# A change to a kernel

A Trainium2 kernel in Tile. Each change is traced through the code before it is run; then its result is given, and at the end why.

## The inputs

From the reference program:

~~~python
D_MODEL = 1024
BATCH = 1
SEQ = 1024
DEPTH = 1
MEM_LEN = 256
GLA_HEADS = 4
GLA_DK = 64
GLA_DV = 128
GLA_RANK = 16
GLA_TAU = 16.0
GLA_CHUNK = 64
GLA_QK = GLA_HEADS * GLA_DK
GLA_V = GLA_HEADS * GLA_DV
FOX_HEADS = 4
FOX_HD = 128
FOX_W = FOX_HEADS * FOX_HD
FOX_BLOCK = 128
MEM_HEADS = 4
MEM_HD = 128
MEM_W = MEM_HEADS * MEM_HD
N_BRANCH = 3
BRANCH_W = 512
D_FF = -(-8 * D_MODEL // (3 * 256)) * 256
EPS = 1e-6
IN_SIZES = (GLA_QK, GLA_QK, GLA_V, GLA_V, GLA_RANK,
            FOX_W, FOX_W, FOX_W, FOX_HEADS,
            MEM_W,
            N_BRANCH * D_MODEL)
IN_WIDTH = sum(IN_SIZES)
IN_OFFSETS = tuple(int(o) for o in np.cumsum(IN_SIZES)[:-1])
kernel_name = "hybrid_gla_fox_mem_parallel_trunk"
_drawn_inputs = setup_inputs
def setup_inputs(seed: int = 0) -> dict:
    key = jax.random.key(seed)
    ks = jax.random.split(key, 24)
    L, D = DEPTH, D_MODEL
    def nrm(k, shape, scale):
        return jax.random.normal(k, shape, jnp.float32) * scale
    def gain(k, shape):
        return 1.0 + 0.02 * jax.random.normal(k, shape, jnp.float32)
    return {
        "x": nrm(ks[0], (BATCH, SEQ, D), 1.0),
        "mem": nrm(ks[1], (BATCH, MEM_LEN, D), 1.0),
        "g_mix": gain(ks[2], (L, D)),
        "w_in": nrm(ks[3], (L, D, IN_WIDTH), D ** -0.5),
        "w_gla_a2": nrm(ks[4], (L, GLA_RANK, GLA_QK), GLA_RANK ** -0.5),
        "b_gla_a": nrm(ks[5], (L, GLA_QK), 0.1),
        "g_gla_out": gain(ks[6], (L, GLA_V)),
        "b_fox_f": nrm(ks[7], (L, FOX_HEADS), 0.1),
        "g_fox_q": gain(ks[8], (L, FOX_HD)),
        "g_fox_k": gain(ks[9], (L, FOX_HD)),
        "g_mem": gain(ks[10], (L, D)),
        "w_mem_kv": nrm(ks[11], (L, D, 2 * MEM_W), D ** -0.5),
        "g_mem_q": gain(ks[12], (L, MEM_HD)),
        "g_mem_k": gain(ks[13], (L, MEM_HD)),
        "b_gate": nrm(ks[14], (L, N_BRANCH * D), 0.1),
        "w_branch": nrm(ks[15], (L, N_BRANCH, BRANCH_W, D), BRANCH_W ** -0.5),
        "w_out": nrm(ks[16], (L, D, D), D ** -0.5),
        "g_ffn": gain(ks[17], (L, D)),
        "w_ffn_gate": nrm(ks[18], (L, D, D_FF), D ** -0.5),
        "w_ffn_up": nrm(ks[19], (L, D, D_FF), D ** -0.5),
        "w_ffn_down": nrm(ks[20], (L, D_FF, D), D_FF ** -0.5),
    }
def setup_inputs(seed=0):
    import zlib
    import numpy as np
    out = dict(_drawn_inputs(seed))
    spreads = {}
    factors = {'g_mix': 3.068,
     'b_gla_a': 3.701,
     'g_gla_out': 8.0,
     'b_fox_f': 5.207,
     'g_fox_q': 8.0,
     'g_fox_k': 8.0,
     'g_mem': 8.0,
     'g_mem_q': 8.0,
     'g_mem_k': 8.0,
     'b_gate': 3.035,
     'g_ffn': 11.713}
    for name, (base, spread) in spreads.items():
        noise = np.random.default_rng([zlib.crc32(name.encode()), seed]).standard_normal(out[name].shape)
        drawn = base * np.exp(spread * noise) if base else spread * noise
        out[name] = __import__('jax').numpy.asarray(drawn.astype(out[name].dtype))
    for name, factor in factors.items():
        out[name] = (out[name] * factor).astype(out[name].dtype)
    return out
~~~

## The kernel

This version passes the check below. Parts that the changes do not touch are left out, as marked.

~~~python
from contextlib import ExitStack
import concourse.bass as bass
import concourse.tile as tile
from concourse import mybir
F32 = mybir.dt.float32
F32R = mybir.dt.float32r
AF = mybir.ActivationFunctionType
ALU = mybir.AluOpType
PSUM = bass.MemoryType.PSUM
DRAM = bass.MemoryType.DRAM
P = 128
S = 1024
D = 1024
KT = 8
M = 256
DFF = 2816
NF = DFF // P
EPS = 1e-6
H2 = (slice(0, 512), slice(512, 1024))
NP = NF // 2
# ... lines 21 to 27 left out
class Lanes:
    def __init__(self):
        self.t, self.lanes, self.n = 0.0, [], 0
    def add(self, gen, rank, filler=False):
        self.n += 1
        self.lanes.append([(filler, rank, self.n), gen, 0.0, None])
        self.lanes.sort(key=lambda x: x[0])
    def run(self, fillers=False):
        while any(fillers or not x[0][0] for x in self.lanes):
# ... lines 37 to 39 left out
            go = [x for x in self.lanes if x[3] is None]
# ... lines 41 to 55 left out
def trunk(tc, xT, memT, wT, wmkv, wmq0, wmq1, wgv, wfox, a2, par, cst, wbr, wout, wfg, wfu, wfd, outT):
    nc = tc.nc
    root = ExitStack()
# ... lines 59 to 61 left out
    cp = pool(root, "const")
# ... lines 63 to 67 left out
    ident = cs[:, 0:P]
    tri = cs[:, P:2 * P]
    after = cs[:, 3 * P:]
    ones = cp.tile([P, P], F32, name="ones")
    mhalf = cp.tile([P, 1], F32, name="mhalf")
    rc = cp.tile([P, KT], F32, name="rc")
    def rsqrt_(out, x, n, inv):
        nc.vector.tensor_scalar(out, x, inv, EPS, ALU.mult, ALU.add)
        nc.gpsimd.tensor_tensor(out, out, mhalf.broadcast_to([P, n]), ALU.pow)
    def row_factors(ssqs, bank, rcol, rb, dg):
        ps = bank()
# ... lines 79 to 87 left out
        for sl in H2:
# ... lines 89 to 101 left out
    hl = [hp_.tile([P, S], F32R, name=f"hl{k}") for k in range(KT)]
# ... lines 103 to 107 left out
    factors = []
# ... lines 109 to 111 left out
        raw = ts_.tile([P, S], F32, tag="raw", bufs=2, name="raw")
        hi = ts_.tile([P, S], F32R, tag="whi", bufs=2, name="whi")
        lo = ts_.tile([P, S], F32R, tag="wlo", bufs=2, name="wlo")
# ... lines 115 to 118 left out
    def t_mm(ps, hi, lo, k, sl, kw=None):
        kw = k if kw is None else kw
        ks = slice(kw * P, (kw + 1) * P)
# ... lines 122 to 144 left out
        raw = tm_.tile([P, 768], F32, tag="raw", bufs=2, name="raw")
        hi = tm_.tile([P, 768], F32R, tag="whi", bufs=5, name="whi")
        lo = tm_.tile([P, 768], F32R, tag="wlo", bufs=5, name="wlo")
# ... lines 148 to 151 left out
    def strip_lane(src, evac):
        w = [tm_load(src[:, sl], 512) for sl in H2]
        pst = [bank("pm", 2), bank("pm", 2)]
# ... lines 155 to 163 left out
        for h, sl in enumerate(H2):
            evac(h, sl, pst[h])
        yield 0, LAG["strip"]
    def mem_group(src, evac):
        pst = [bank("pm", 2), bank("pm", 2)]
# ... lines 169 to 181 left out
    def group_lane(src, n, nm, evac, gate=None):
# ... lines 183 to 196 left out
        nc.scalar.activation(hi, ps, AF.Copy, scale=g)
# ... lines 198 to 213 left out
    ssq = [sp.tile([P, S], F32, name="ssq"), ts_.tile([P, S], F32, tag="gz", bufs=1, name="ssq_b")]
# ... lines 215 to 218 left out
    def w0_load(pl, src, n, *tags):
        raw, hi, lo = (pl.tile([P, n], t, tag=tag, bufs=b, name="w0") for t, tag, b in tags)
        def part(a, b, c):
            nc.sync.dma_start(raw[:, a:b], src[:, c + a:c + b])
            nc.vector.tensor_copy(hi[:, a:b], raw[:, a:b])
            nc.vector.tensor_tensor(lo[:, a:b], raw[:, a:b], hi[:, a:b].bitcast(F32), ALU.subtract)
# ... lines 225 to 229 left out
    for k in range(KT):
        xr = sp.tile([P, S], F32, tag="xr", bufs=5, name="xr")
        g = pr[:, C_GMIX + k:C_GMIX + k + 1]
        for sl in H2 if k == 0 else (slice(0, S),):
# ... lines 234 to 247 left out
        sq = sp.tile([P, S], F32, tag="sq", bufs=2, name="sq") if k > 1 else ssq[k]
# ... lines 249 to 256 left out
    z0 = [sp.tile([P, S], F32, tag="sq", bufs=2, name="z0") for j in range(2)]
    for j in range(2):
        for h, sl in enumerate(H2):
# ... lines 260 to 263 left out
        yield from row_factors(ssq[:1], lambda: bank("at", 3), rc, rbc, sp.tile([P, S], F32, tag="xr", bufs=5, name="diag"))
# ... lines 265 to 273 left out
    def mem_lane():
        for q in range(2):
# ... lines 276 to 280 left out
            sq = sp.tile([P, 4, M], F32, tag="xr", bufs=5, name="msq")
# ... lines 282 to 285 left out
        ps = bank("at", 3)
# ... lines 287 to 289 left out
        ready = []
# ... lines 291 to 318 left out
    lanes.add(gate_lane(range(2, 24)), 9, filler=True)
# ... lines 320 to 358 left out
    def cross_lane(units):
        for h, u in units:
            yield lambda: qT[h, u // 2][2] if (h, u // 2) in qT else None
            qa, qb, _ = qT[h, u // 2]
# ... lines 363 to 404 left out
        yield from group_lane(wmq1, M, KT, mq_evac(1), gate=lambda m: 0 if crossed[0] >= (3 if m < 4 else 7) else None)
# ... lines 406 to 420 left out
    at = [gp.tile([P, 512], F32, name=f"at{i}") for i in range(2)]
# ... lines 422 to 433 left out
    def gla_pair(pair):
# ... lines 435 to 437 left out
        for sl in H2:
# ... lines 439 to 442 left out
        nc.scalar.activation(e, e, AF.Exp, scale=-1.0)
# ... lines 444 to 446 left out
        for sl in H2:
            nc.vector.tensor_tensor_scan(cum[:, sl], smask, z[:, sl], 0.0, ALU.mult, ALU.add)
        last = chunks(cum)[:, :, 63:64]
# ... lines 450 to 456 left out
        gate = [gp.tile([P, S], F32, tag="gate", bufs=2, name="gate") for h in range(2)]
# ... lines 458 to 467 left out
        nc.scalar.activation(eb, eb, AF.Exp, scale=1.0 / 16)
        nc.vector.tensor_tensor(ko, kk, eb, ALU.mult)
        ec = gp.tile([P, S], F32, tag="gt", bufs=3, name="ec")
        nc.scalar.activation(ec, cum, AF.Exp, scale=-1.0 / 16)
        nc.vector.tensor_tensor(kk, kk, ec, ALU.mult)
        ea = gp.tile([P, S], F32, tag="gt", bufs=3, name="ea")
        nc.scalar.activation(ea, cum, AF.Exp, scale=1.0 / 16)
# ... lines 475 to 498 left out
        for hf in range(2):
# ... lines 500 to 547 left out
            def out_norm(hf=hf, osb=osb, oss=oss):
# ... lines 549 to 552 left out
                for h in range(2):
                    yield lambda h=h: 0 if len(gated) > h else None
                    ps = bank("at", 3)
                    for t in range(4):
                        nc.tensor.transpose(ps[:, t * P:(t + 1) * P], osb[:, h, t, :], ident)
                    gsl = gate[h][:, H2[hf]]
                    hd = pair * 2 + h
                    nc.vector.scalar_tensor_tensor(gsl, ps, gs[:, hd:hd + 1], gsl, ALU.mult, ALU.mult)
                    nc.sync.dma_start(y_d[hd][:, H2[hf]], gsl)
                    yield 430, LAG["bank"]
                ends.append(lanes.t)
            lanes.add(out_norm(), 0)
        yield lambda: 0 if len(ends) == 2 else None
    def forget_lane():
        z, e = (gp.tile([P, KT, 4], F32, name=f"lf{i}") for i in range(2))
        nc.vector.tensor_tensor(z, gf[:, :, 16:20], pr[:, C_BF:C_BF + 4].unsqueeze(1).broadcast_to([P, KT, 4]), ALU.add)
        nc.scalar.activation(e, z, AF.Abs)
        nc.scalar.activation(e, e, AF.Exp, scale=-1.0)
# ... lines 571 to 574 left out
        nc.vector.scalar_tensor_tensor(z, z, 0.0, e, ALU.min, ALU.subtract)
        nc.vector.tensor_copy(lf, z.unsqueeze(1).broadcast_to([P, 4, KT, 4]))
# ... lines 577 to 581 left out
        ps = bank("at", 3)
        nc.tensor.matmul(ps[:, :P], after, fl(lf), start=True, stop=False)
        nc.tensor.matmul(ps[:, :P], ones, fl(later), start=False, stop=True)
        rs = gp.tile([P, 2 * P], F32, name="rs")
        nc.scalar.copy(rs[:, :P], ps[:, :P])
        yield 430, 1500
        ps = bank("at", 3)
        nc.tensor.transpose(ps[:, :P], rs[:, :P], ident)
        nc.scalar.copy(rs[:, P:], ps[:, :P])
# ... lines 591 to 595 left out
    G.close()
    F = ExitStack()
    fp = pool(F, "fox", side="right")
    identr = fp.tile([P, P], F32R, name="identr")
    negr = fp.tile([P, P], F32R, name="negr")
    nc.gpsimd.tensor_copy(identr, ident)
# ... lines 602 to 604 left out
    def fox_evac(h):
        now, out = {}, qkv[h]
        def evac(m, ps):
            t = m % 4
            if t == 0:
                now["raw"] = fp.tile([P, 4, M], F32, tag="qk", bufs=2, name="qk")
                now["ss"] = fp.tile([P, 8], F32, tag="ss", bufs=2, name="ss")
                out["v"].append((fp.tile([P, 4, P], F32R, tag="vh", bufs=3, name="vh"),
# ... lines 613 to 615 left out
            nc.scalar.activation(raw[:, t, :], ps[:, :M], AF.Copy, scale=r)
# ... lines 617 to 619 left out
            if t == 3:
                def queries_keys():
                    rsqrt_(ss, ss, 8, 1.0 / P)
                    rv = raw.rearrange("p t (h c) -> p (t h) c", c=P)
                    nc.vector.tensor_tensor(rv, rv, ss.unsqueeze(2).broadcast_to([P, 8, P]), ALU.mult)
                    yield 0, LAG["fox_q"]
                    for w, (nm, g, bufs) in enumerate((("q", gs[:, 4:5], 2), ("k", pr[:, C_FK:C_FK + 1], 3))):
                        ps2 = bank("at", 3)
                        for i in range(4):
                            nc.tensor.transpose(ps2[:, i * P:(i + 1) * P], raw[:, i, w * P:(w + 1) * P], ident)
# ... lines 630 to 632 left out
                        out[nm].append((a, b, lanes.t + LAG["split"]))
# ... lines 634 to 636 left out
    def fox_proj_lane():
        for h in range(4):
            def gate(m, h=h):
                if m % 4:
                    return 0
                return 0 if done[0] >= (4 * h - 2 if m == 0 else 4 * h) else None
            yield from group_lane(wfox[h], 384, KT, fox_evac(h), gate=gate)
    def fox_lane():
        tail = None
        for h in range(4):
            for j in range(4):
# ... lines 648 to 651 left out
                nc.sync.dma_start(R[:, :W].rearrange("p (t k) -> p t k", k=P), r_d[j:j + 1, :2 * j + 2, h, :].broadcast_to([P, 2 * j + 2, P]))
                nc.gpsimd.tensor_tensor(R[:, W - P:W], R[:, W - P:W], cs[:, 2 * P:3 * P], ALU.add)
                pp = []
                for t in range(2):
# ... lines 656 to 662 left out
                    for c in range(nch):
                        n = min(512, w - c * 512)
                        ka, kb = kvq["k"][c][:2]
                        ps = bank("at", 3)
# ... lines 667 to 671 left out
                        cc = slice(c * 512, c * 512 + n)
                        nc.vector.tensor_tensor_reduce(sc[:, cc], ps[:, :n], R[:, cc], 1.0,
                                                       -3.0e38 if c == 0 else mx[:, c - 1:c], ALU.add, ALU.max, mx[:, c:c + 1])
                        yield 3 * max(n, 256) / 2.4 + 54, 0
                    nc.vector.tensor_scalar(mx[:, 2:3], mx[:, nch - 1:nch], -1.0, None, ALU.mult)
                    nc.scalar.activation(sc[:, :w], sc[:, :w], AF.Exp, bias=mx[:, 2:3], accum_out=sm)
                    nc.vector.reciprocal(sm, sm)
                    nc.vector.tensor_scalar(sc[:, :w], sc[:, :w], sm, None, ALU.mult)
                    pp.append(sc)
# ... lines 681 to 686 left out
                for kp in range(j + 2):
                    if kp <= j:
                        pt = bank("at", 3)
                        n = 512 if kp < j else 384
                        for kb in range(2):
                            for t in range(2):
                                if kp == j and kb == 1 and t == 0:
                                    continue
                                c = kb * M + t * P if n == 512 or kb == 0 else M
                                ks = (2 * kp + kb) * P
                                nc.tensor.transpose(pt[:, c:c + P], pp[t][:, ks:ks + P], ident)
                        a = fp.tile([P, 512], F32R, tag="pa", bufs=2, name="pa")
                        b = fp.tile([P, 512], F32R, tag="pb", bufs=2, name="pb")
                        nc.scalar.copy(a[:, :n], pt[:, :n])
                        nc.vector.tensor_tensor(b[:, :n], pt[:, :n], a[:, :n].bitcast(F32), ALU.subtract)
                        def pv(h=h, j=j, kp=kp, n=n, a=a, b=b, o=o, v=kvq["v"]):
                            for kb in range(2):
                                va, vb = (x[:, (2 * kp + kb) % 4, :] for x in v[(2 * kp + kb) // 4])
                                sl = slice(kb * M, min(n, kb * M + M))
# ... lines 706 to 709 left out
                            if kp == j:
                                y = fp.tile([P, M], F32, tag="y", bufs=2, name="y")
                                nc.scalar.copy(y, o)
                                nc.sync.dma_start(y_d[4 + h][:, j * M:(j + 1) * M], y)
                        wait.append((pv, lanes.t + 428 + LAG["fox_pt"]))
# ... lines 715 to 730 left out
    F.close()
    TM.close()
    lanes.run(True)
    def load_split(pl, src, n, tag, rb, hb, lb=None):
        raw = pl.tile([P, n], F32, tag=tag + "r", bufs=rb, name="raw")
        nc.sync.dma_start(raw, src)
        hi = pl.tile([P, n], F32R, tag=tag + "h", bufs=hb, name="hi")
        lo = pl.tile([P, n], F32R, tag=tag + "l", bufs=lb or hb, name="lo")
        nc.scalar.copy(hi, raw)
        nc.vector.tensor_tensor(lo, raw, hi.bitcast(F32), ALU.subtract)
        return hi, lo
    def mm3(pst, hi, lo, xs, first, last, more=False):
        for ps, (a, _) in zip(pst, xs):
            nc.tensor.matmul(ps, hi, a, start=first, stop=False, skip_group_check=more)
        for ps, (_, b) in zip(pst, xs):
            nc.tensor.matmul(ps, hi, b, start=False, stop=False, skip_group_check=more)
        for ps, (a, _) in zip(pst, xs):
# ... lines 748 to 758 stand in the diff
        raw = yp.tile([P, S], F32, tag="yr", bufs=2, name="raw")
        nc.sync.dma_start(raw, src)
        y_n[0] += 1
        if y_n[0] % 5 == 0:
            return split(fifth(), fifth(), raw)
        return split(yp.tile([P, S], F32R, tag="yh", bufs=4, name="hi"), yp.tile([P, S], F32R, tag="yl", bufs=4, name="lo"),
                     raw)
    def split(hi, lo, raw):
        nc.scalar.copy(hi, raw)
        nc.vector.tensor_tensor(lo, raw, hi.bitcast(F32), ALU.subtract)
        return hi, lo
# ... lines 770 to 783 stand in the diff
            for jj in range(4):
# ... lines 785 to 791 stand in the diff
                    for k in range(4):
                        c = (j2 * 4 + k) * P
                        mm3(pst, hi[:, c:c + P], lo[:, c:c + P], [(ys[k][0][:, s], ys[k][1][:, s]) for s in H2],
# ... lines 795 to 879 stand in the diff
            if first:
                self.at = {"A11": (*first, 0), "A12": (*first, 512)}
        def load(self):
            self.ra, self.rb = w4(), w4()
            nc.sync.dma_start(self.ra, self.src[:, 0:S])
            nc.sync.dma_start(self.rb, self.src[:, S:2 * S])
        def a(self):
# ... lines 887 to 943 stand in the diff
        banks = {}
        for i, (bk, an, bn) in enumerate(SEQ):
            first = bk not in banks
            if first:
                banks[bk] = bank8()
            ps = banks[bk]
            for k in range(nk):
                (ah, al), (bh, bl) = A(an, k), B(bn, k)
                mm3([ps], ah, al, [(bh, bl)], first and k == 0, k == nk - 1, not first)
                if k == nk - 1:
                    reads[i](ps)
                yield
    hB = lambda name, k: hops[name, k]
    class Pair:
# ... lines 958 to 963 stand in the diff
                nc.scalar.copy(t[i][l], ps)
            return read
        def plus(self, t, i, l, then):
            def read(ps):
                add(t[i][l], ps, t[i][l])
                then(i, l)
            return read
        def reads(self, t, then, last):
            return [self.keep(t, 0, 0), self.plus(t, 0, 0, then), self.keep(t, 0, 1), self.keep(t, 1, 1),
# ... lines 973 to 991 stand in the diff
            sub(t4, b21, t2)
            for i, t in enumerate((b11, b21, t2, t1, t3, b22, t4)):
                nc.gpsimd.dma_start(act_d[p][i], t)
    class Sums:
        def __init__(self, p):
            self.p, ta, tb = p, w4(), w4()
            self.t = [t[:, s] for t in (ta, tb) for s in H2]
            for o in range(4):
                nc.sync.dma_start(self.t[o].rearrange("p (j c) -> p j c", c=P),
                                  wfd[:, p, :, o, :].rearrange("j p c -> p j c"))
        def make(self):
            a11, a12, a22, a21 = self.t
            add(a22, a21, a22)
            sub(a21, a11, a21)
            sub(a11, a22, a11)
            sub(a12, a12, a11)
            for o, t in enumerate((a11, a22, a21, a12)):
                nc.gpsimd.dma_start(sum_d[self.p][:, :, o, :].rearrange("j p c -> p j c"),
                                    t.rearrange("p (j c) -> p j c", c=P))
    ORDER = ("B11", "B21", "T2", "T1", "T3", "B22", "T4")
    acc = [[None, None] for j in range(KT)]
# ... lines 1013 to 1062 stand in the diff
            ops[x] = split(hi, lo, lo.bitcast(F32))
        del raw[:k]
# ... lines 1065 to 1155 stand in the diff
                              wfd[jj, p0:p0 + n, :, 0:2, :].rearrange("n p o c -> p n o c"))
            for w in range(2):
                for q in range(n):
                    nc.sync.dma_start(self.raws[1 + w][:, q, :].rearrange("p (o c) -> p o c", c=P),
                                      sum_d[p0 + q][jj, :, 2 * w:2 * w + 2, :])
            nc.sync.dma_start(self.raws[3], wfd[jj, p0:p0 + n, :, 2, :].rearrange("n p c -> p n c"))
# ... lines 1162 to 1168 stand in the diff
                    "A22": (3, 0)}[name]
            return tuple(t[:, k, o:o + P] for t in self.hl[w])
    steps = [(b, jj, sum(DOWN[:b]), n) for b, n in enumerate(DOWN) for jj in range(4)]
    share = lambda i, n: 7 * n * (i + 1) // 11 - 7 * n * i // 11
    da = tc.manual_schedule(engines={mybir.EngineType.DVE, mybir.EngineType.Activation})
    da.__enter__()
    pairs += [Pair() for p in range(2, NP)]
    strip = [g0, u0, g1] + [Strip(w[p]) for p in range(1, NP) for w in (wfg, wfu)][1:]
    strip[3].load()
    for n in range(2, 2 * NP):
        p, up = n // 2, n % 2
        end = n == 2 * NP - 1
        q = q2 if n == 2 else pairs[p].up(strip[n].get) if up else pairs[p].gate(strip[n].get)
        nxt = None if end else strip[n + 1]
        if end:
# ... lines 1184 to 1193 stand in the diff
                sums.make()
            if i == 0 and up and p == 4:
                sums = Sums(0)
            if i == 3 and up and p == 4:
                sums.make()
            if end:
                left(name, 4)
                if i in (2, 4, 5, 6):
                    wts.part()
                if i > 1:
                    part(share(i - 2, DOWN[0]))
            else:
                if i == 2:
                    nxt.a()
                if i == 4:
                    nxt.b()
                if i == 5:
                    nxt.c_sums()
                    nxt.d()
                if i == 6:
                    nxt.c()
# ... lines 1215 to 1220 stand in the diff
        wts = Weights(*steps[s_ + 1][1:]) if s_ + 1 < len(steps) else None
        j1, j2 = jj, jj + 4
        if b == 1:
            xs = {j: w4() for j in (j1, j2)}
            for j, x in xs.items():
                for h, sl in enumerate(H2):
                    nc.sync.dma_start(x[:, sl], x_d[j][h])
        if jj == 1 and not end:
            need(p0 + n, DOWN[b + 1])
        def into(j, h, done):
            def read(ps):
                if acc[j][h] is None:
                    acc[j][h] = cell("acc")
                    nc.scalar.copy(acc[j][h], ps)
                    return
                t = acc[j][h]
                add(t, ps, t)
                if done and end:
                    nc.sync.dma_start(outT[j][:, H2[h]], t)
            return read
        q = products(w.get, lambda name, k: ops[name, p0 + k], n,
                     [into(j1, 0, False), into(j1, 0, True), into(j1, 1, False), into(j2, 1, False),
                      into(j2, 1, True), into(j1, 1, True), into(j2, 0, True)])
        for i, (_, _, name) in enumerate(SEQ):
            go(q, n)
            if jj == 0 and i < 6:
                part(share(5 + i, n))
            if jj == 3 and not end:
                left(name, n)
            if s_ == 1 and i == 1:
                pairs[NP - 1].store(NP - 1)
            if b == 1 and i in (3, 5):
                j = j1 if i == 3 else j2
                for h, sl in enumerate(H2):
                    add(acc[j][h], acc[j][h], xs[j][:, sl])
            if wts and i in (2, 4, 5, 6):
                wts.part()
            if i > 1 and jj == 3 and not end:
                part(share(i - 2, DOWN[b + 1]))
        go(q)
    da.__exit__(None, None, None)
    pe.__exit__(None, None, None)
    root.close()
def kernel(**inputs):
# ... lines 1265 to 1268 left out
    cc = np.ascontiguousarray
    def strips(w):
        k, n = w.shape[0] // P, w.shape[1] // P
        return cc(w.reshape(k, P, n, P).transpose(2, 1, 0, 3)).reshape(n, P, k * P)
    def group(w):
        return cc(w.reshape(4, 2, P, w.shape[1]).transpose(0, 2, 1, 3)).reshape(4, P, 2 * w.shape[1])
    def pairs(w):
        n = w.shape[1] // 256
        return cc(w.reshape(2, 4, P, n, 2, P).transpose(3, 2, 4, 0, 1, 5)).reshape(n, P, 2 * S)
    cols = lambda v: cc(v.reshape(-1, P).T)
# ... lines 1279 to 1282 left out
    sl = lambda v, i, n=P: v[:, i * n:(i + 1) * n]
# ... lines 1284 to 1287 left out
    cst[:, 2 * P:3 * P] = np.where(idx[None, :] > idx[:, None], -1e30, 0.0)
# ... lines 1289 to 1293 left out
    ins = {
        "xT": cc(a["x"][0].T).reshape(KT, P, S),
        "memT": cc(a["mem"][0].T.reshape(2, 4, P, M).transpose(0, 2, 1, 3)),
        "wT": np.concatenate([strips(np.concatenate([sl(gq, p), sl(gk, p), sl(gg, 2 * p), sl(gg, 2 * p + 1)], axis=1))
                              for p in range(2)] + [strips(bg)]),
        "wmkv": np.stack([group(sl(a["w_mem_kv"][0], g, M)) for g in (0, 2, 1, 3)]),
        "wmq0": group(np.concatenate([mq[:, :M], ga1, ff], axis=1)),
        "wmq1": group(mq[:, M:]),
        "wgv": np.stack([group(sl(gv, p, M)) for p in range(2)]),
        "wfox": np.stack([group(np.concatenate([sl(fq, h), sl(fk, h), sl(fv, h)], axis=1)) for h in range(4)]),
# ... lines 1304 to 1311 stand in the diff
                  .transpose(3, 1, 2, 0, 4)),
    }
    nc = bacc.Bacc("TRN2", target_bir_lowering=False, num_devices=1)
    aps = [nc.dram_tensor(f"in_{n}", v.shape, mybir.dt.from_np(v.dtype), kind="ExternalInput").ap()
           for n, v in ins.items()]
    aps.append(nc.dram_tensor("outT", (KT, P, S), F32, kind="ExternalOutput").ap())
    with tile.TileContext(nc, schedule_with_timeline_sim=True) as tc:
        trunk(tc, *aps)
    r = run_bass_kernel_spmd(nc, [{f"in_{n}": v for n, v in ins.items()}], core_ids=[0])
    return cc(r.results[0]["outT"].reshape(D, S).T).reshape(1, S, D)
~~~

## The check

Each version is built for the chip and then run in the instruction-level simulator with its race detector on. The run must end, and the outputs must be finite and agree with the reference within bounds. A version can fail by a data race, a semaphore race, a deadlock, NaN or inf, wrong values, a read of memory that it has not written, or a refusal by the build. The simulator fills memory that was never written with NaN and refuses most reads of bytes that still belong to an earlier tile. Tile gives a tile its slot at its first write; tiles of one tag take their slots in the order in which the code first writes them, while other ready work may be reordered; a deadlock over slots is found when the kernel is built. The race detector takes semaphore waits and drains, with what follows from them, as order. Queue order serves between TensorE's matmuls and transposes, except in the row-tile case below; on another engine it does not order a compute instruction's write after an earlier compute instruction's read, whatever the distance. It also counts as data races, when nothing orders them, two engines on one PSUM bank and 32-partition quadrant, reads included; two matmuls from different row tiles of one tiling mode into one bank and quadrant; and two Pool instructions in which different Q7 cores both read or both write the same 16 partitions, the cores being counted from each operand's start partition. A wait on an engine's compute instruction covers its earlier compute instructions. Most reads of SBUF or PSUM bytes last written under another tensor's name are refused, padding included.

## Change 1, to the kernel above

~~~diff
--- before.py
+++ after.py
@@ -748,11 +748,15 @@
             nc.tensor.matmul(ps, lo, a, start=False, stop=last, skip_group_check=more)
     A.close()
     ap_ = pool(root, "acc", side="right")
+    fp_ = pool(root, "factors", side="right")
+    rb = fp_.tile([P, S], F32, name="rb")
+    nc.gpsimd.memset(rb, 0.0)
     Y = ExitStack()
     wp = pool(Y, "wstage", side="right")
     load_w = lambda src: load_split(wp, src, S, "w", 2, 2)
     yp = pool(Y, "y", side="right")
     y5 = pool(Y, "y5", side="right")
+    wx = pool(Y, "w_first", side="right")
     fifth = lambda: y5.tile([P, S], F32R, tag="fifth", bufs=2, name="fifth")
     y_n = [0]
     def load_y(src):
@@ -770,14 +774,25 @@
     ps8 = pool(root, "ps8", space=PSUM)
     bank8 = lambda: ps8.tile([P, 512], F32, tag="ps", bufs=8, name="ps")
     xp = pool(root, "weights")
-    four = lambda tag, dt=F32R: xp.tile([P, S], dt, tag=tag, bufs=2, name=tag)
-    two = lambda tag, dt=F32R, name=None: xp.tile([P, 512], dt, tag=tag, bufs=2, name=name or tag)
-    cell = lambda name: ap_.tile([P, 512], F32, tag="cell", bufs=18, name=name)
-    acc = [[cell("acc") for h in range(2)] for k in range(KT)]
-    BM = ExitStack()
-    mp = pool(BM, "merged")
-    mgh = [mp.tile([P, S], F32R, name=f"mgh{k}") for k in range(KT)]
-    mgl = [mp.tile([P, S], F32R, name=f"mgl{k}") for k in range(KT)]
+    one = lambda pl, tag, dt=F32R, n=1, w=S: pl.tile([P, w], dt, tag=tag, bufs=n, name=tag)
+    a4 = lambda: (one(xp, "ah"), one(xp, "al"))
+    s2_ = lambda: (one(xp, "s2h"), one(xp, "s2l"))
+    hp1 = pool(root, "h2a")
+    hp2 = pool(root, "h2b")
+    RING = {"B11": hp1, "B21": hp1, "T2": hp2, "T1": hp2}
+    slot = lambda name: tuple(RING[name].tile([P, 512], F32R, tag=name + x, bufs=4, name=name + x) for x in "hl")
+    cell = lambda name: ap_.tile([P, 512], F32, tag="cell", bufs=16, name=name)
+    add = lambda o, a, b: nc.vector.tensor_tensor(o, a, b, ALU.add)
+    sub = lambda o, a, b: nc.vector.tensor_tensor(o, a, b, ALU.subtract)
+    mul = lambda o, a, b: nc.vector.tensor_tensor(o, a, b, ALU.mult)
+    cells = lambda name: {(j, h): cell(name) for js, h in ((range(4), 0), (range(4), 1), (range(4, 8), 1), (range(4, 8), 0))
+                          for j in js}
+    am = cells("am")
+    mg = {}
+    def half_split(name, k, raw):
+        mg[name, k] = hi, lo = slot(name)
+        nc.scalar.activation(hi, raw, AF.Copy, scale=0.5)
+        nc.vector.scalar_tensor_tensor(lo, raw, 0.5, hi.bitcast(F32), ALU.mult, ALU.subtract)
     def merge_lane():
         for n, br in enumerate((2, 0, 1)):
             ys = [load_y(y_d[br * 4 + k]) for k in range(4)]
@@ -785,7 +800,7 @@
                 tgs = [wp.tile([P, S], F32, tag="tg", bufs=2, name="tg") for j2 in range(2)]
                 hi, lo = load_w(wbr[br, jj])
                 for j2 in range(2):
-                    j = jj * 2 + j2
+                    j = jj + 4 * j2
                     tg = tgs[j2]
                     nc.sync.dma_start(tg, tg_d[br * 8 + j])
                     pst = [bank8(), bank8()]
@@ -795,85 +810,45 @@
                             k == 0, k == 3)
                     for h, s in enumerate(H2):
                         if n == 0:
-                            nc.vector.scalar_tensor_tensor(acc[j][h], tg[:, s], 1.0, pst[h], ALU.add, ALU.mult)
+                            nc.vector.scalar_tensor_tensor(am[j, h], tg[:, s], 1.0, pst[h], ALU.add, ALU.mult)
                         else:
                             nc.vector.scalar_tensor_tensor(tg[:, s], tg[:, s], 1.0, pst[h], ALU.add, ALU.mult)
-                            nc.gpsimd.tensor_tensor(acc[j][h], acc[j][h], tg[:, s], ALU.add)
-                        if n == 2:
-                            nc.scalar.activation(mgh[j][:, s], acc[j][h], AF.Copy, scale=0.5)
-                            nc.vector.scalar_tensor_tensor(mgl[j][:, s], acc[j][h], 0.5, mgh[j][:, s].bitcast(F32),
-                                                           ALU.mult, ALU.subtract)
+                            nc.gpsimd.tensor_tensor(am[j, h], am[j, h], tg[:, s], ALU.add)
+                    if n == 2 and j2 == 0:
+                        m11, m12 = am[jj, 0], am[jj, 1]
+                        half_split("B11", jj, m11)
+                        sub(m11, m12, m11)
+                        half_split("T1", jj, m11)
+                    if n == 2 and j2 == 1:
+                        m21, m22 = am[jj + 4, 0], am[jj + 4, 1]
+                        half_split("B21", jj, m21)
+                        sub(m11, m22, m11)
+                        half_split("T2", jj, m11)
+                        sub(m12, m22, m12)
+                        sub(m21, m21, m11)
     merge_lane()
-    wout0 = four("l4"), four("l4")
-    raw = wp.tile([P, S], F32, tag="wr", bufs=2, name="raw")
-    nc.sync.dma_start(raw, wout[0])
-    nc.scalar.copy(wout0[0], raw)
-    nc.vector.tensor_tensor(wout0[1], raw, wout0[0].bitcast(F32), ALU.subtract)
+    wo_a, wo_s = a4(), s2_()
+    ra = wp.tile([P, S], F32, tag="wr", bufs=2, name="raw")
+    rb_, sa = (one(wx, "wx", F32, 2) for i in range(2))
+    nc.sync.dma_start(ra, wout[0][:, 0:S])
+    nc.sync.dma_start(rb_, wout[0][:, S:2 * S])
+    split(*wo_a, ra)
+    add(sa[:, 512:], rb_[:, :512], rb_[:, 512:])
+    sub(sa[:, :512], sa[:, 512:], ra[:, :512])
+    split(*wo_s, sa)
     Y.close()
-    hp1 = pool(root, "h2a", side="right")
+    hp3 = pool(root, "h2c", side="right")
+    RING.update({n: hp3 for n in ("T3", "B22", "T4")})
+    xq = pool(root, "weights2", side="right")
+    s3_ = lambda: (one(xq, "s3h"), one(xq, "s3l"))
+    d2_ = lambda: (one(xq, "d2h", n=2, w=512), one(xq, "d2l", n=2, w=512))
     ws = pool(root, "wstage2", side="right")
-    a4 = lambda: (ws.tile([P, S], F32R, tag="ah", bufs=1, name="ah"), ws.tile([P, S], F32R, tag="al", bufs=1, name="al"))
-    w4 = lambda: ws.tile([P, S], F32, tag="w4", bufs=6, name="w4")
-    h4 = lambda: four("h4")
-    l4 = lambda: four("l4")
-    h2 = lambda: two("h2")
-    l2 = lambda: two("l2")
-    add = lambda o, a, b: nc.vector.tensor_tensor(o, a, b, ALU.add)
-    sub = lambda o, a, b: nc.vector.tensor_tensor(o, a, b, ALU.subtract)
-    mul = lambda o, a, b: nc.vector.tensor_tensor(o, a, b, ALU.mult)
+    w4 = lambda dt=F32: ws.tile([P, S], dt, tag="w4", bufs=6, name="w4")
     x_d = [[dp.tile([P, 512], F32, name=f"x_d{j}_{h}") for h in range(2)] for j in range(KT)]
     act_d = [dp.tile([7, P, 512], F32, name=f"act_d{p}") for p in range(NP)]
     sum_d = [dp.tile([4, P, 4, P], F32, name=f"sum_d{p}") for p in range(NP)]
-    x1 = [[None, None] for j in range(KT)]
     hops = {}
     gain = lambda k: pr[:, C_GFFN + k:C_GFFN + k + 1]
-    wo = {0: wout0}
-    def out_w(i):
-        if i < 2 * KT:
-            raw = w4()
-            nc.sync.dma_start(raw, wout[i % KT])
-            wo[i] = split(*(a4() if i % 3 == 1 else (h4(), l4())), raw)
-    out_w(1)
-    def out_half(h):
-        sl = H2[h]
-        ssq = two("l2", F32, "ssq")
-        for j in range(KT):
-            x1[j][h] = x = cell("x1")
-            nc.sync.dma_start(x, xT[j][:, sl])
-            out_w(h * KT + j + 2)
-            hi, lo = wo.pop(h * KT + j)
-            ps = bank8()
-            for k in range(KT):
-                ks = slice(k * P, (k + 1) * P)
-                mm3([ps], hi[:, ks], lo[:, ks], [(mgh[k][:, sl], mgl[k][:, sl])], k == 0, k == KT - 1)
-            add(x, x, ps)
-            nc.gpsimd.dma_start(x_d[j][h], x)
-            sq = two("h2", F32, "sq") if j else ssq
-            nc.scalar.activation(sq, x, AF.Square)
-            if j:
-                add(ssq, ssq, sq)
-            yield ssq
-    def half_factors(ssq):
-        rcol = cp.tile([P, 4], F32, tag="rcol", bufs=2, name="rcol")
-        dg = two("h2", F32, "dg")
-        ps = bank8()
-        for t in range(4):
-            nc.tensor.matmul(ps[:, t:t + 1], ssq[:, t * P:(t + 1) * P], ones[:, 0:1], start=True, stop=True)
-        rsqrt_(rcol, ps[:, :4], 4, 1.0 / D)
-        nc.vector.tensor_tensor(dg.rearrange("p (t c) -> p t c", c=P), ident.unsqueeze(1).broadcast_to([P, 4, P]),
-                                rcol.unsqueeze(2).broadcast_to([P, 4, P]), ALU.mult)
-        yield
-        ps = bank8()
-        nc.tensor.matmul(ps, ones, dg, start=True, stop=True)
-        yield ps
-    def hop(pl, tag, n, src):
-        return split(pl.tile([P, 512], F32R, tag=tag + "h", bufs=n, name=tag + "h"),
-                     pl.tile([P, 512], F32R, tag=tag + "l", bufs=n, name=tag + "l"), src)
-    def early(src):
-        raw = w4()
-        nc.sync.dma_start(raw, src[:, 0:S])
-        return split(ep.tile([P, S], F32R, tag="eh", bufs=2, name="eh"),
-                     ep.tile([P, S], F32R, tag="el", bufs=2, name="el"), raw)
     class Strip:
         def __init__(self, src, first=None):
             self.src, self.at = src, {}
@@ -887,57 +862,30 @@
             if not self.at:
                 h, l = split(*a4(), self.ra)
                 self.at = {"A11": (h, l, 0), "A12": (h, l, 512)}
-        def b(self, own=True):
+        def b_sums(self):
             sa, ra, rb_ = w4(), self.ra, self.rb
             self.s2, s1 = sa[:, :512], sa[:, 512:]
             add(s1, rb_[:, :512], rb_[:, 512:])
             sub(self.s2, s1, ra[:, :512])
-            h, l = split(*((h4(), l4()) if own else a4()), sa)
+            return sa
+        def b(self, own=True):
+            sa = self.b_sums()
+            h, l = split(*(s2_() if own else a4()), sa)
             self.at.update({"S2": (h, l, 0), "S1": (h, l, 512)})
         def c_sums(self):
             self.sb = w4()
             sub(self.sb[:, 512:], self.ra[:, 512:], self.s2)
             sub(self.sb[:, :512], self.ra[:, :512], self.rb[:, :512])
-        def c(self):
-            h, l = split(h4(), l4(), self.sb)
+        def c(self, own=True):
+            h, l = split(*(s3_() if own else s2_()), self.sb)
             self.at.update({"S3": (h, l, 0), "S4": (h, l, 512)})
         def d(self):
-            h, l = split(h2(), l2(), self.rb[:, 512:])
+            h, l = split(*d2_(), self.rb[:, 512:])
             self.at["A22"] = (h, l, 0)
         def get(self, name, k):
             h, l, o = self.at[name]
             o += k * P
             return h[:, o:o + P], l[:, o:o + P]
-    for ssq in out_half(0):
-        if ssq is not None and x1[1][0] is None:
-            E = ExitStack()
-            ep = pool(E, "early", side="right")
-    fac = half_factors(ssq)
-    for j, ssq in enumerate(out_half(1)):
-        if j == 0:
-            next(fac)
-        if j == 1:
-            rb = next(fac)
-        if 1 <= j <= 4:
-            for k in (2 * j - 2, 2 * j - 1):
-                x = x1[k][0]
-                nc.vector.scalar_tensor_tensor(x, x, gain(k), rb, ALU.mult, ALU.mult)
-                hops["B11" if k < 4 else "B21", k % 4] = hop(hp1, "ha", 8, x)
-        if j == 4:
-            e1 = early(wfu[0])
-        if j == 5:
-            e2 = early(wfg[1])
-        if j == 6:
-            g0 = Strip(wfg[0])
-            g0.load()
-            g0.a()
-        x = x1[j][1]
-        nc.scalar.activation(x, x, AF.Copy, scale=gain(j))
-        if j > 3:
-            sub(x, x, x1[j - 4][1])
-    fac = half_factors(ssq)
-    BM.close()
-    hp2 = pool(root, "h2b")
     SEQ = (("b", "A11", "B11"), ("a", "A12", "B21"), ("b", "S2", "T2"), ("c", "S1", "T1"), ("b", "S3", "T3"),
            ("c", "S4", "B22"), ("b", "A22", "T4"))
     def products(A, B, nk, reads):
@@ -958,6 +906,7 @@
         def __init__(self):
             self.g = [[None, None], [None, None]]
             self.u = [[None, None], [None, None]]
+            self.T = None
         def keep(self, t, i, l):
             def read(ps):
                 t[i][l] = cell("t")
@@ -973,19 +922,38 @@
                     self.plus(t, 1, 1, then), self.plus(t, 0, 1, then), last]
         def gate(self, w):
             g = self.g
+            def then(i, l):
+                def act():
+                    t, r = g[i][l], rb[:, H2[l]]
+                    mul(t, t, r)
+                    nc.scalar.activation(t, t, AF.Silu)
+                    nc.gpsimd.tensor_tensor(t, t, r, ALU.mult)
+                if late is None:
+                    act()
+                else:
+                    late.append(act)
             def last(ps):
-                g[1][0] = cell("t")
-                nc.scalar.activation(g[1][0], ps, AF.Silu)
-            return products(w, hB, 4, self.reads(g, lambda i, l: nc.scalar.activation(g[i][l], g[i][l], AF.Silu), last))
+                t, r = cell("t"), rb[:, H2[0]]
+                g[1][0] = t
+                mul(t, ps, r)
+                nc.scalar.activation(t, t, AF.Silu)
+                nc.gpsimd.tensor_tensor(t, t, r, ALU.mult)
+            return products(w, hB, 4, self.reads(g, then, last))
         def up(self, w):
             g, u = self.g, self.u
             def last(ps):
                 u[1][0] = cell("t")
                 mul(u[1][0], ps, g[1][0])
-            return products(w, hB, 4, self.reads(u, lambda i, l: mul(u[i][l], u[i][l], g[i][l]), last))
+            def then(i, l):
+                act = lambda: mul(u[i][l], u[i][l], g[i][l])
+                if late is None:
+                    act()
+                else:
+                    late.append(act)
+            return products(w, hB, 4, self.reads(u, then, last))
         def store(self, p):
             (b11, b12), (b21, b22) = self.u
-            t1, t2, t3, t4 = (cell("T") for i in range(4))
+            t1, t2, t3, t4 = self.T or [cell("T") for i in range(4)]
             sub(t1, b12, b11)
             sub(t2, b22, t1)
             sub(t3, b22, b12)
@@ -1013,50 +981,21 @@
     ops = {}
     wanted = []
     raw = []
-    free = {"ha": 0, "hb": 0, "hc": 0}
+    free = dict.fromkeys(ORDER, 0)
     def feed():
         for x in list(wanted):
             name, p = x
-            pl, tag, n = ring(name)
-            if free[tag]:
-                free[tag] -= 1
+            if free[name]:
+                free[name] -= 1
                 wanted.remove(x)
-                hi = pl.tile([P, 512], F32R, tag=tag + "h", bufs=n, name=tag + "h")
-                lo = pl.tile([P, 512], F32R, tag=tag + "l", bufs=n, name=tag + "l")
+                hi, lo = slot(name)
                 nc.sync.dma_start(lo.bitcast(F32), act_d[p][ORDER.index(name)])
                 raw.append((x, hi, lo))
     def need(p0, n):
         wanted.extend((name, p) for _, _, name in SEQ for p in range(p0, p0 + n))
         feed()
     def left(name, n):
-        free[ring(name)[1]] += n
-        feed()
-    def part(k=99):
-        for x, hi, lo in raw[:k]:
-            ops[x] = split(hi, lo, lo.bitcast(F32))
-        del raw[:k]
-    ORDER = ("B11", "B21", "T2", "T1", "T3", "B22", "T4")
-    acc = [[None, None] for j in range(KT)]
-    ops = {}
-    wanted = []
-    raw = []
-    free = {"ha": 0, "hb": 0, "hc": 0}
-    def feed():
-        for x in list(wanted):
-            name, p = x
-            pl, tag, n = ring(name)
-            if free[tag]:
-                free[tag] -= 1
-                wanted.remove(x)
-                hi = pl.tile([P, 512], F32R, tag=tag + "h", bufs=n, name=tag + "h")
-                lo = pl.tile([P, 512], F32R, tag=tag + "l", bufs=n, name=tag + "l")
-                nc.sync.dma_start(lo.bitcast(F32), act_d[p][ORDER.index(name)])
-                raw.append((x, hi, lo))
-    def need(p0, n):
-        wanted.extend((name, p) for _, _, name in SEQ for p in range(p0, p0 + n))
-        feed()
-    def left(name, n):
-        free[ring(name)[1]] += n
+        free[name] += n
         feed()
     def part(k=99):
         for x, hi, lo in raw[:k]:
@@ -1065,91 +1004,168 @@
     def go(gen, n=99):
         for _ in zip(range(n), gen):
             pass
+    ve = tc.manual_schedule(engines={mybir.EngineType.DVE, mybir.EngineType.Activation})
+    ve.__enter__()
+    wo = [Strip(w) for w in wout]
+    wo[0].at = {"A11": (*wo_a, 0), "A12": (*wo_a, 512), "S2": (*wo_s, 0), "S1": (*wo_s, 512)}
+    g0, u0, g1 = Strip(wfg[0]), Strip(wfu[0]), Strip(wfg[1])
     pairs = [Pair(), Pair()]
-    g0.b()
-    g0.c_sums()
-    g0.c()
-    g0.d()
-    u0, g1 = Strip(wfu[0], e1), Strip(wfg[1], e2)
-    q0, q1, q2 = pairs[0].gate(g0.get), pairs[0].up(u0.get), pairs[1].gate(g1.get)
-    def raw_lo(name, k, raw):
-        pl, tag, n = ring(name)
-        hi = pl.tile([P, 512], F32R, tag=tag + "h", bufs=n, name=tag + "h")
-        lo = pl.tile([P, 512], F32R, tag=tag + "l", bufs=n, name=tag + "l")
-        nc.scalar.copy(hi, raw)
-        hops[name, k] = hi, lo
-        return lambda: sub(lo, raw, hi.bitcast(F32))
-    def staggered(name, work, between=None):
-        last = None
-        for k in range(4):
-            raw = work(k)
-            lo = raw_lo(name, k, raw)
-            if last:
-                last()
-            last = lo
-            if between and k == 1:
-                between()
-        last()
-    def t2_sum(k):
-        t3, t2 = x1[k + 4][1], t2s[k]
-        mul(t3, t3, rb)
-        add(t2, t3, x1[k][0])
-        return t2
-    def t1_sum(k):
-        b12, t1 = x1[k][1], x1[k][0]
-        mul(b12, b12, rb)
-        sub(t1, b12, t1)
-        return t1
-    def b22_sum(k):
-        add(x1[k][1], x1[k + 4][1], x1[k][1])
-        return x1[k][1]
-    def t4_sum(k):
-        sub(x1[k + 4][0], x1[k + 4][0], t2s[k])
-        return x1[k + 4][0]
-    ve = tc.manual_schedule(engines={mybir.EngineType.DVE})
-    ve.__enter__()
-    go(q0, 4)
-    next(fac)
-    go(q0, 4)
-    rb = next(fac)
-    t2s = [t[:, s] for t in (w4(), w4()) for s in H2]
-    ring = lambda name: RING.get(name, (hp2, "hb", 16))
-    RING = {"B11": (hp1, "ha", 8), "B21": (hp1, "ha", 8)}
-    staggered("T2", t2_sum)
-    go(q1, 8)
+    late = []
+    x1 = cells("x1")
+    def load_x(j, h, eng=nc.sync):
+        eng.dma_start(x1[j, h], xT[j][:, H2[h]])
+    def ready(j, h):
+        x, sl = x1[j, h], H2[h]
+        nc.gpsimd.dma_start(x_d[j][h], x)
+        sq = bank8()
+        nc.scalar.activation(sq, x, AF.Square)
+        add(rb[:, sl], rb[:, sl], sq)
+        nc.scalar.activation(x, x, AF.Copy, scale=gain(j))
+    def out_reads(j):
+        def plus(i, h, last):
+            def read(ps):
+                x = x1[j + 4 * i, h]
+                add(x, x, ps)
+                if last:
+                    ready(j + 4 * i, h)
+            return read
+        return [plus(0, 0, False), plus(0, 0, True), plus(0, 1, False), plus(1, 1, False), plus(1, 1, True),
+                plus(0, 1, True), plus(1, 0, True)]
+    def op(name, k, raw):
+        hops[name, k] = split(*slot(name), raw)
+    def ops_of(name, ks, make=None):
+        where = {"B11": (0, 0), "T1": (0, 0), "T2": (0, 0), "T3": (0, 1), "B21": (4, 0), "T4": (4, 0), "B22": (4, 1)}
+        j, h = where[name]
+        lo = None
+        for k in ks:
+            raw = x1[k + j, h]
+            if make:
+                make(k)
+            hi, l = hops[name, k] = slot(name)
+            nc.scalar.copy(hi, raw)
+            if lo:
+                lo()
+            lo = lambda l=l, raw=raw, hi=hi: sub(l, raw, hi.bitcast(F32))
+        lo()
+    t1 = lambda k: sub(x1[k, 0], x1[k, 1], x1[k, 0])
+    t2 = lambda k: sub(x1[k, 0], x1[k + 4, 1], x1[k, 0])
+    t3 = lambda k: sub(x1[k, 1], x1[k + 4, 1], x1[k, 1])
+    t4 = lambda k: sub(x1[k + 4, 0], x1[k + 4, 0], x1[k, 0])
+    first = range(3)
+    wo[0].load()
+    load_x(0, 0)
+    for k in range(4):
+        half_split("T3", k, am[k, 1])
+    load_x(0, 1, nc.gpsimd)
+    wo[1].load()
+    mB = lambda name, k: mg[name, k]
+    e1 = None
+    for n in range(4):
+        q = products(wo[n].get, mB, 4, out_reads(n))
+        nxt = wo[n + 1] if n < 3 else g0
+        for i, (_, _, name) in enumerate(SEQ):
+            go(q, 4)
+            if n == 0 and i == 0:
+                wo[0].b_sums()
+                wo[0].c_sums()
+                wo[0].c()
+            if n == 0 and i == 1:
+                for k in range(4):
+                    half_split("B22", k, am[k + 4, 1])
+                load_x(4, 1, nc.gpsimd)
+                wo[0].d()
+            if n == 0 and i == 3:
+                for k in range(4):
+                    half_split("T4", k, am[k + 4, 0])
+                load_x(4, 0, nc.gpsimd)
+            if n == 3:
+                if i == 0:
+                    ops_of("B11", first)
+                if i == 1:
+                    ops_of("B21", first)
+                if i == 2:
+                    ops_of("B11", [3])
+                if i == 3:
+                    e1 = w4(F32R), w4(F32R)
+                    ops_of("T1", first, t1)
+                    split(*e1, e_raw)
+                    u0.at = {"A11": (*e1, 0), "A12": (*e1, 512)}
+            if i == 2:
+                nxt.a()
+            if i == 4:
+                nxt.b()
+            if n == 3 and i == 4:
+                ops_of("T2", first, t2)
+            if i == 5:
+                nxt.c_sums()
+                nxt.d()
+            if i == 6 and n < 3:
+                nxt.c()
+            for m in [1] if n == 0 and i == 3 else [2] if n == 0 and i == 6 else [3] if n == 1 and i == 2 else []:
+                for j, h in ((m, 0), (m, 1), (m + 4, 1), (m + 4, 0)):
+                    load_x(j, h)
+            if i == 6 and n == 2:
+                e_raw = w4()
+                nc.sync.dma_start(e_raw, wfu[0][:, 0:S])
+            if i == 6 and n < 3:
+                (wo[n + 2] if n < 2 else g0).load()
+        go(q)
+    q0, q1, q2 = pairs[0].gate(g0.get), pairs[0].up(u0.get), None
+    rcol = cp.tile([P, KT], F32, name="rcol")
     u0.load()
-    u0.b(False)
-    staggered("T1", t1_sum)
-    go(q2, 8)
-    E.close()
-    hp3 = pool(root, "h2c")
-    RING["T4"] = (hp3, "hc", 4)
+    ops_of("T1", [3], t1)
+    ops_of("B21", [3])
+    ops_of("T2", [3], t2)
     go(q0, 4)
     go(q1, 4)
-    staggered("T3", lambda k: x1[k + 4][1])
-    u0.c_sums()
+    ps = bank8()
+    for t in range(KT):
+        nc.tensor.matmul(ps[:, t:t + 1], rb[:, t * P:(t + 1) * P], ones[:, 0:1], start=True, stop=True)
+    rsqrt_(rcol, ps[:, :KT], KT, 1.0 / D)
+    ops_of("T3", range(4), t3)
+    nc.vector.tensor_tensor(rb.rearrange("p (t c) -> p t c", c=P), ident.unsqueeze(1).broadcast_to([P, KT, P]),
+                            rcol.unsqueeze(2).broadcast_to([P, KT, P]), ALU.mult)
     go(q0, 4)
     go(q1, 4)
-    staggered("B22", b22_sum, lambda: (u0.c(), u0.d()))
+    pst = [bank8(), bank8()]
+    for ps, sl in zip(pst, H2):
+        nc.tensor.matmul(ps, ones, rb[:, sl], start=True, stop=True)
+    for ps, sl in zip(pst, H2):
+        nc.scalar.copy(rb[:, sl], ps)
+    u0.b(False)
+    g0.c()
+    go(q0, 4)
+    late.pop(0)()
+    go(q0, 4)
+    ops_of("B22", range(4))
+    for act in late:
+        act()
+    late = None
+    u0.c_sums()
+    go(q1, 8)
+    u0.c(False)
+    u0.d()
+    g1.load()
+    go(q0, 4)
+    ops_of("T4", range(4), t4)
+    go(q1, 4)
+    g1.a()
     go(q0, 4)
     go(q1, 4)
-    staggered("T4", t4_sum)
-    go(q0, 4)
-    go(q1, 4)
-    g1.load()
     g1.b()
     go(q0, 4)
     go(q1, 4)
     g1.c_sums()
+    g1.d()
     g1.c()
-    g1.d()
     ve.__exit__(None, None, None)
+    q2 = pairs[1].gate(g1.get)
     class Weights:
         def __init__(self, jj, p0, n):
             self.n = n
             three = lambda t: t[:, :n * 2 * P].rearrange("p (n c) -> p n c", c=2 * P)
-            one = lambda t: t[:, :n * P].rearrange("p (n c) -> p n c", c=P)
-            self.forms = [three] * 3 + [one]
+            single = lambda t: t[:, :n * P].rearrange("p (n c) -> p n c", c=P)
+            self.forms = [three] * 3 + [single]
             self.raws = [f(w4()) for f in self.forms]
             self.hl = []
             nc.sync.dma_start(self.raws[0].rearrange("p n (o c) -> p n o c", c=P),
@@ -1162,7 +1178,7 @@
         def part(self):
             i = len(self.hl)
             f = self.forms[i]
-            h, l = (f(t) for t in (a4() if i == 0 else (h4(), l4()) if i < 3 else (h2(), l2())))
+            h, l = (f(t) for t in (a4, s2_, s3_, d2_)[i]())
             self.hl.append(split(h, l, self.raws[i]))
         def get(self, name, k):
             w, o = {"A11": (0, 0), "A12": (0, P), "S2": (1, 0), "S1": (1, P), "S3": (2, 0), "S4": (2, P),
@@ -1184,10 +1200,8 @@
             wts = Weights(*steps[0][1:])
             need(0, DOWN[0])
         for i, (_, _, name) in enumerate(SEQ):
-            if n == 2 and i < 2:
-                continue
             go(q, 4)
-            if i == (2 if n == 2 else 0) and not up:
+            if i == 0 and not up:
                 pairs[p - 1].store(p - 1)
                 sums = Sums(p)
             if i == 3 and not up:
@@ -1215,6 +1229,7 @@
                     if n + 2 < 2 * NP:
                         strip[n + 2].load()
         go(q)
+    pairs[NP - 1].T = [cell("T") for i in range(4)]
     for s_, (b, jj, p0, n) in enumerate(steps):
         end = p0 + n == NP
         w = wts
@@ -1304,8 +1319,8 @@
         "a2": cc(a["w_gla_a2"][0]),
         "par": cc(par),
         "cst": cst,
-        "wbr": cc(a["w_branch"][0].reshape(3, 4, P, 4, 2, P).transpose(0, 3, 2, 4, 1, 5)).reshape(3, 4, P, S),
-        "wout": strips(a["w_out"][0]),
+        "wbr": cc(a["w_branch"][0].reshape(3, 4, P, 2, 4, P).transpose(0, 4, 2, 3, 1, 5)).reshape(3, 4, P, S),
+        "wout": cc(a["w_out"][0].reshape(2, 4, P, 2, 4, P).transpose(4, 2, 3, 0, 1, 5)).reshape(4, P, 2 * S),
         "wfg": pairs(a["w_ffn_gate"][0]),
         "wfu": pairs(a["w_ffn_up"][0]),
         "wfd": cc(a["w_ffn_down"][0].reshape(NP, 2, P, 2, 4, P)[:, [0, 1, 1, 0], :, [0, 0, 1, 1]]
~~~

### Trace

Step 1. Inventory, in diff order.
- Pool "factors": `rb`, [P,S] F32, with a Pool memset. Pool "w_first" holds two F32 tiles.
- Weight tiles come from `one`/`a4`/`s2_`. Operand rings are `slot(name)`, 4 bufs per name. Tag "cell" goes from 18 to 16 bufs. `am` is 16 cells, and the merged tiles go away.
- Merge loop: `j = jj + 4 * j2`, with Strassen sums made in place.
- First wout strip: `wo_a`, `wo_s`. Pool weights2 is added, and h2c moves up and to the right side. `w4` keeps 6 bufs.
- `out_w`, `out_half`, `half_factors`, `hop` and `early` are removed. `Strip` is split into `b_sums`, `c(own)` and `d2_`.
- `Pair`: `rb` is now applied in the gate, `late` defers work, and `store` may use `self.T`.
- `free` is counted per name. The duplicated feed block is removed.
- New out-projection: `x1 = cells("x1")`, `ready`, `ops_of`, and the DVE/Activation manual schedule.
- First FFN products: new order around `rcol`, `rb` and `late`.
- `Weights.part`, the n == 2 loop, the final `T` cells, and the host layouts of wbr and wout.

Step 2. Do the host layouts match? wbr is reshaped (3, 4, P, 2, 4, P) and transposed (0,4,2,3,1,5), giving [branch, jj, row, j2, k, col]. Output block 4*j2 + jj equals `j = jj + 4 * j2`, and `c = (j2 * 4 + k) * P` agrees. wout becomes [n, row, khalf, outhalf, k, col]? Its reshape is (2,4,P,2,4,P), axes (khalf, k, row, outhalf, n, col), and transpose (4,2,3,0,1,5) gives n, row, outhalf, khalf, k, col. Columns 0:512 are A11, 512:1024 A12, then A21, A22. `wo_a` gets A11|A12. `sa` gets S1 = A21+A22 and S2 = S1-A11. These agree with `Strip.b_sums`.

Step 3. Are the merged right-hand forms correct? At j2 = 0, m11 is split to B11, then becomes m12-m11 = T1. At j2 = 1 it becomes m22-T1 = T2. m12 becomes m22-m12 = T3, and m21 becomes m21-T2 = T4 after B21 is split. Later T3 comes from `am[k, 1]`, B22 from `am[k + 4, 1]` and T4 from `am[k + 4, 0]`. The FFN's `sub(t4, b21, t2)` has the same sign. The algebra holds.

Step 4. Do the x1 loads find cells? `am` fills 16. `am[k, 0]` is last read by `sub(m21, m21, m11)`, so four slots are free for `load_x(0, 0)`. The T3 splits free four more, then B22 (n=0, i=1) four, then T4 (n=0, i=3) four. Strips m = 1, 2, 3 load after that, by n=1, i=2. Sixteen x1 tiles then fill the 16 slots exactly, with none over.

Step 5. Does the squared sum touch legal memory? `sq = bank8()` is fp32 PSUM written by ScalarE, and `add(rb[:, sl], rb[:, sl], sq)` has one PSUM input. The memset writes `rb` first. The Trainium skill's PSUM page allows both accesses. The gate's Pool multiply `nc.gpsimd.tensor_tensor(t, t, r, ALU.mult)` uses SBUF cells and `rb` only.

Step 6. Does `w4` (6 slots) hold out? At n=0: wo[0].ra/rb, wo[1].ra/rb, sa, sb make six, and wo[0]'s four free before wo[1].b. At the end of n=2: e_raw, g0.ra, g0.rb. At n=3, i=3 the two e1 tiles make five, and `split(*e1, e_raw)` frees one. g0's sa and sb make six. After g0.c_sums and g0.d, ra/rb/sa are dead, so u0.load makes five; q1's first two products end the two e1 tiles before `u0.b(False)`, whose sum makes four. `g0.c()` then frees sb for u0's next sum. This closes with nothing to spare.

Step 7. Are operand rings free for refilling at n=3? B11 is refilled after product i=0, B21 after i=1, T1 after i=3, T2 after i=4 although its product is i=2. Each comes after its readers. The k=3 pieces wait until after the last `go(q)`, when x1[7, 0] is finished by read 6. Each name needs four slots; B11 `first` plus [3] is four.

Step 8. Which x1 cells are live at the first FFN product? After `ops_of("T2", [3], t2)` the code runs `go(q0, 4)`.
- x1[k, 0], k=0..3, now holds T2 and is read later by `t4 = lambda k: sub(x1[k + 4, 0], x1[k + 4, 0], x1[k, 0])`.
- x1[k+4, 0] is read by the same line.
- x1[k, 1] is read later by `t3` and by the T3 split.
- x1[k+4, 1] is read later by `t3` and by `ops_of("B22", range(4))`.
That is 4+4+4+4 = 16 live cells in a tag with `bufs=16`.

Step 9. Does `go(q0, 4)` ask for another cell? `zip(range(4), gen)` pulls four times. The fourth pull is k = 3 = nk-1 and runs `reads[0](ps)`, which is `keep(t, 0, 0)`: `t[i][l] = cell("t")`, then `nc.scalar.copy(t[i][l], ps)`. That is a first write, the 17th live cell. `go(q1, 4)` then does the same for u, the 18th. `late` does not help, since it defers only `then`, not `keep`.

Step 10. Can a cell be released before that copy? Releases need the T3 work: `ops_of("T3", range(4), t3)` ends the life of x1[k, 1] with `nc.scalar.copy(hi, raw)` on Activation and `sub` on DVE. Both stand later in the code. `ve = tc.manual_schedule(engines={mybir.EngineType.DVE, mybir.EngineType.Activation})` was entered before the out projection and is still open, so Activation keeps code order. The T3 copy stands behind the keep copy, and the keep copy waits for a slot that only the T3 copy and its successors can free. That is a cycle.

Step 11. Was this paid for before the change? There 18 cells held 16 x1 tiles plus the first g and first u. T2 lived in `t2s` from `w4`, and `staggered("T1", t1_sum)` released x1[k][0] before q2 needed a third. The new text keeps T2 in x1[k, 0] and still needs 18 before T3, with only 16.

Step 12. Remaining places, briefly. `Pair.store` with `pairs[NP - 1].T` takes four more cells of the same tag, later than the cycle. The `rb` overwrite by the diagonal follows the column-sum matmuls that read it, a dependency Tile tracks. Neither comes earlier.

Step 13. Weighing. The algebra, rings and staging tiles trace clean. The cell tag is short by one at the first kept product, and by two before T3, under fixed Activation order. The cycle lies in slot allocation, so it should appear while the kernel is built, before any value is computed. A space refusal cannot be summed from the printed lines, and the smaller cell count makes it less likely. The forecast is a deadlock over "cell" slots at the first `keep` of `pairs[0].gate`.

Verdict before the run: it deadlocks (chance of passing: 4 in 100).

### Result

The version deadlocked.

~~~text
DeadlockException: Deadlock detected!
Tile t_9144 (needed by I-9145, InstTensorCopy from kernel.py::913) is waiting for a slot of tag 'cell' of pool 'acc' (bufs=16); all of that tag's slots are held by x1_8394, x1_8395, x1_8396, x1_8397, x1_8398, x1_8399, x1_8400, x1_8401, x1_8402, x1_8403, x1_8404, x1_8405, x1_8406, x1_8407, x1_8408, x1_8409.
If the tiles on a line above must be live at the same time, raise bufs= for their tag or give some of them another tag.
  line 1333, in kernel: with tile.TileContext(nc, schedule_with_timeline_sim=True) as tc:
~~~

## Trying a fix

Steps 8 to 10 found it: the sixteen holders `x1_8394` to `x1_8409` fill `cell` (`bufs=16`), and t_9144, line 913's keep copy I-9145, is the 17th. The repair must end four x1 lives before that copy; moving the T3 line up costs no space.

~~~diff
--- before.py
+++ after.py
@@ -1117,4 +1117,5 @@
     ops_of("B21", [3])
     ops_of("T2", [3], t2)
+    ops_of("T3", range(4), t3)
     go(q0, 4)
     go(q1, 4)
@@ -1123,5 +1124,4 @@
         nc.tensor.matmul(ps[:, t:t + 1], rb[:, t * P:(t + 1) * P], ones[:, 0:1], start=True, stop=True)
     rsqrt_(rcol, ps[:, :KT], KT, 1.0 / D)
-    ops_of("T3", range(4), t3)
     nc.vector.tensor_tensor(rb.rearrange("p (t c) -> p t c", c=P), ident.unsqueeze(1).broadcast_to([P, KT, P]),
                             rcol.unsqueeze(2).broadcast_to([P, KT, P]), ALU.mult)
~~~

The T3 pieces need only finished x1 tiles and ring slots last read by the out projection, so they free x1[0..3, 1] before any keep. Two g and u pairs then need at most four slots before B22 frees four more; T4 follows at 14 live cells. No space is added. The remaining risk is a second fault in later weights or down products that the deadlock hid. Chance of passing: 77 in 100.

The patched version passed the check.

The run confirms that ending the `x1[k, 1]` lives before the first keeps cures the deadlock, and no second fault showed; the patched version was not run on a chip. The forecast's "Two g and u pairs" is wrong: before B22 the kept tiles are three g and one u, still four. "The repair must end four x1 lives before that copy" asks too much: that copy needs one free slot, and the first u keep needs a second. The patch gives up doing the T3 splits after `rsqrt_`. Raising `bufs` to 18 would take 4 KiB more per partition.

## Why change 1 failed

A tile takes its slot at its first write, and a slot comes back only after the last use of its holder. The check's text gives the first half, and the manual schedule keeps DVE and Activation in code order, so a release that needs an Activation copy written behind the waiting one cannot serve it. Earlier, 18 slots and T2 in `t2s` from `w4` protected these lines.

On a chip. The build stops while the instructions are being ordered, so no program exists and nothing reaches a chip.

The trace in hindsight. The forecast of the trace was right. Steps 8 to 10 decided it.

Step 7 is false in "The k=3 pieces wait until after the last `go(q)`": `ops_of("B11", [3])` stands at n == 3, i == 2, inside the loop. Only the T1, B21 and T2 pieces come directly after it. The fault does not depend on this.

The patched version's pass closes the doubt about the four cells in `Pair.store`, as far as the check goes. It also settles the space total that step 13 left open, since the patch adds no tile.

To carry over. When a change cuts the slots of a shared tag or lengthens the lives of its tiles, count the live tiles at each first write of that tag, old lines included. Where the count exceeds `bufs`, some release must be able to run without waiting for that write; under a manual schedule that lists the write's engine, one that needs work written behind it on that engine cannot.
